# A change to a kernel

A Trainium2 kernel in Tile for eight cores. Each change is traced through the code before it is run; then its result is given, and at the end why.

## The inputs

From the reference program:

~~~python
D_MODEL = 1024
BATCH = 1
SEQ = 512
DEPTH = 2
GRID_W = 64
CTX_LEN = 256
N_DIFF_HEADS = 6
DIFF_HEAD_DIM = 64
DIFF_V_DIM = 2 * DIFF_HEAD_DIM
N_FOURIER_GROUPS = 4
FOURIER_GROUP_DIM = 64
ATTN_QK_W = N_DIFF_HEADS * 2 * DIFF_HEAD_DIM
ATTN_V_W = N_DIFF_HEADS * DIFF_V_DIM
FOURIER_W = N_FOURIER_GROUPS * FOURIER_GROUP_DIM
EVEN_IN_W = 2 * ATTN_QK_W + ATTN_V_W + FOURIER_W
EVEN_MIX_W = ATTN_V_W + FOURIER_W
CONV_K = 3
N_EXPERTS = 16
EC_CAPACITY_FACTOR = 2
D_EXPERT = 1024
ROPE_BASE = 10000.0
Q_BLOCK = 128
EPS = 1e-6
N_EVEN = (DEPTH + 1) // 2
N_ODD = DEPTH // 2
kernel_name = 'hybrid_diffattn_fourier_shortconv_ecmoe_dit'
_drawn_inputs = setup_float32
def setup_float32(seed: int = 0) -> dict:
    key = jax.random.key(0)
    ks = jax.random.split(key, 24)
    def nrm(k, shape, s):
        return jax.random.normal(k, shape, jnp.float32) * s
    D = D_MODEL
    return {
        'x': nrm(ks[0], (BATCH, SEQ, D), 1.0),
        'c': nrm(ks[1], (BATCH, D), 1.0),
        'ctx': nrm(ks[2], (BATCH, CTX_LEN, D), 1.0),
        'c_ctx': nrm(ks[3], (D,), 1.0),
        'ada_w': nrm(ks[4], (DEPTH, D, 6 * D), 0.5 * D ** -0.5),
        'ada_b': nrm(ks[5], (DEPTH, 6 * D), 0.02),
        'norm_mix': 1.0 + nrm(ks[6], (DEPTH, D), 0.02),
        'norm_ffn': 1.0 + nrm(ks[7], (DEPTH, D), 0.02),
        'attn_w_in': nrm(ks[8], (N_EVEN, D, EVEN_IN_W), D ** -0.5),
        'attn_q_norm': 1.0 + nrm(ks[9], (N_EVEN, DIFF_HEAD_DIM), 0.02),
        'attn_k_norm': 1.0 + nrm(ks[10], (N_EVEN, DIFF_HEAD_DIM), 0.02),
        'lam_q1': nrm(ks[11], (N_EVEN, DIFF_HEAD_DIM), 0.1),
        'lam_k1': nrm(ks[12], (N_EVEN, DIFF_HEAD_DIM), 0.1),
        'lam_q2': nrm(ks[13], (N_EVEN, DIFF_HEAD_DIM), 0.1),
        'lam_k2': nrm(ks[14], (N_EVEN, DIFF_HEAD_DIM), 0.1),
        'attn_subln': 1.0 + nrm(ks[15], (N_EVEN, DIFF_V_DIM), 0.02),
        'attn_w_out': nrm(ks[16], (N_EVEN, EVEN_MIX_W, D), EVEN_MIX_W ** -0.5),
        'conv_w_in': nrm(ks[17], (N_ODD, D, 3 * D), D ** -0.5),
        'conv_w': nrm(ks[18], (N_ODD, CONV_K, D), CONV_K ** -0.5),
        'conv_w_out': nrm(ks[19], (N_ODD, D, D), D ** -0.5),
        'router_w': nrm(ks[20], (DEPTH, D, N_EXPERTS), D ** -0.5),
        'moe_w_gate': nrm(ks[21], (DEPTH, N_EXPERTS, D, D_EXPERT), D ** -0.5),
        'moe_w_up': nrm(ks[22], (DEPTH, N_EXPERTS, D, D_EXPERT), D ** -0.5),
        'moe_w_down': nrm(ks[23], (DEPTH, N_EXPERTS, D_EXPERT, D), D_EXPERT ** -0.5),
    }
def setup_float32(seed=0):
    import zlib
    import numpy as np
    out = dict(_drawn_inputs(seed))
    spreads = {}
    factors = {'norm_mix': 4.19,
     'norm_ffn': 6.275,
     'attn_q_norm': 8.0,
     'attn_k_norm': 8.0,
     'lam_k1': 6.627,
     'lam_q2': 7.221,
     'lam_k2': 8.0,
     'attn_subln': 8.0}
    for name, (base, spread) in spreads.items():
        noise = np.random.default_rng([zlib.crc32(name.encode()), seed]).standard_normal(out[name].shape)
        drawn = base * np.exp(spread * noise) if base else spread * noise
        out[name] = __import__('jax').numpy.asarray(drawn.astype(out[name].dtype))
    for name, factor in factors.items():
        out[name] = (out[name] * factor).astype(out[name].dtype)
    return out
def setup_inputs():
    return {k: jnp.asarray(v).astype(jnp.bfloat16) for k, v in setup_float32(0).items()}
~~~

## The kernel

This version passes the check below. Parts that the changes do not touch are left out, as marked.

~~~python
import numpy as np
from concourse import mybir
import concourse.bass as bass
F = mybir.dt
ACT = mybir.ActivationFunctionType
ALU = mybir.AluOpType
AX = mybir.AxisListType
GROUPS = [list(range(8))]
EPS = 1e-6
def input_shard_spec():
    a = ("core_a", "core_b", "hbm")
    return {
        "moe_w_gate": (None, a, None, None),
        "moe_w_up": (None, a, None, None),
        "moe_w_down": (None, a, None, None),
        "ada_w": (None, None, a),
        "ada_b": (None, a),
        "conv_w": (None, None, a),
# ... lines 19 to 25 stand in the diff
    f = inv[d % 16]
    isrow = (d < 32).astype(np.float32)
    sign = np.where((p % 32) < 16, -1.0, 1.0).astype(np.float32)
    r8 = np.arange(8, dtype=np.float32)
    c64 = np.arange(64, dtype=np.float32)
    cr = np.cos(f[:, None] * r8) * isrow[:, None]
    cc = np.cos(f[:, None] * c64) * (1 - isrow)[:, None]
    sr = np.sin(f[:, None] * r8) * (isrow * sign)[:, None]
    sc = np.sin(f[:, None] * c64) * ((1 - isrow) * sign)[:, None]
# ... lines 35 to 41 stand in the diff
    dft = dft.reshape(4, 128, 1024).transpose(1, 0, 2)
    k = np.arange(64)
    a64 = 2 * np.pi * ((k[:, None] * k[None, :]) % 64) / 64
    t64 = np.zeros((8, 64, 64), np.float16)
    for r in range(8):
        j = (r % 2) * 32 + np.arange(32)
        t64[r, :, :32] = np.cos(a64[:, j])
        t64[r, :, 32:] = -np.sin(a64[:, j])
    tok = 4 * p[:, None] + np.arange(4)[None, :]
    oth = (4 * np.arange(128)[None, :] + np.arange(4)[:, None]).reshape(-1)
    import ml_dtypes
    tb = np.where(oth[None, None, :] < tok[:, :, None], -1e-37, 0.0).astype(ml_dtypes.bfloat16)
    return c32, np.ascontiguousarray(dft), t64, tb
def kernel(tc, ins, outs):
# ... lines 56 to 63 left out
    V, S, P, T, Q = nc.vector, nc.scalar, nc.gpsimd, nc.tensor, nc.sync
    pid = nc.partition_id()
    es = contextlib.ExitStack()
    with es:
        cp = es.enter_context(tc.sbuf_pool(name="cp", bufs=1))
        wp = es.enter_context(tc.sbuf_pool(name="wp", bufs=1))
        ps = es.enter_context(tc.psum_pool(name="ps", bufs=1))
        def big(shape, dt, name):
            return ps.tile(shape, dt, name=name, tag="big", bufs=3)
        last = {}
        def chained(q, inst):
            prev = last.get(q)
            if prev is not None:
                tc.add_manual_dep(inst.ins, prev, mybir.DependencyInfo(mybir.DependencyClass.NoSync, mybir.DependencyReason.DATA))
            last[q] = inst.ins.name
            return inst
        def ld(out, in_):
            return chained("q", Q.dma_start(out=out, in_=in_))
        def sml(shape, dt, name):
            return ps.tile(shape, dt, name=name, tag="sml", bufs=2)
        def exchange(jobs, shared):
            with tc.collective(replica_groups=GROUPS, shared_outs=[s[:] for s in shared], sems=len(jobs)) as cc:
                for sem, (o, i, kw, acq) in zip(cc.sems, jobs):
                    inc = cc.remote_dma_broadcast_einops(o, i, remote_sem=sem, **kw)
                    cc.wait_inc(sem, inc, acquire=[acq])
        def col(ap, shape):
            return ap.unsqueeze(2).to_broadcast(shape)
        c32 = cp.tile([128, NC32], F.float32, name="c32")
        rows = cp.tile([32, 128], F.bfloat16, name="rows")
        rows2 = cp.tile([32, 128], F.bfloat16, name="rows2")
        ident_b = cp.tile([128, 128], F.bfloat16, name="ident_b")
        ident_h = cp.tile([128, 128], F.float16, name="ident_h")
        adaw = cp.tile([128, 8, 768], F.bfloat16, name="adaw", tag="adaw")
        adab = cp.tile([1, 2, 768], F.bfloat16, name="adab")
        asrc = ins["ada_w"][0].rearrange("(k p) f -> p k f", p=128)
        ld(rows[0:8], ins["c"][0].rearrange("(k p) -> k p", p=128))
        chained("act0", S.dma_start(out=rows[8:16], in_=ins["c_ctx"][:].rearrange("(k p) -> k p", p=128)))
        for n in range(4):
            ld(adaw[:, 2 * n:2 * n + 2], asrc[:, 2 * n:2 * n + 2])
        chained("act0", S.dma_start(out=rows[16:32], in_=ins["norm_mix"][:].rearrange("l (k p) -> (l k) p", p=128)))
        chained("act0", S.dma_start(out=adab[:], in_=ins["ada_b"][:].unsqueeze(0)))
        S.preload_act_table_set("natural_log_exp_and_others")
        at = tc.sbuf_pool(name="attn", bufs=1)
        A = at.__enter__()
# ... lines 108 to 121 stand in the diff
        mskn, msks = c32[0:4, o0 + 210:o0 + 211], c32[0:4, o0 + 211:o0 + 212]
        V.memset(rows2[:], 0.0)
# ... lines 124 to 140 stand in the diff
        T.transpose(prm_ps[:, 0:32], rows[:], ident_b[0:32, 0:32])
        prm = cp.tile([128, 64], F.float32, name="prm")
        cvec, nmix, nffn = prm[:, 0:16], prm[:, 16:32], prm[:, 32:48]
        gq, gk, subl = prm[:, 48:49], prm[:, 49:50], prm[:, 50:51]
        cw = prm[:, 51:54]
        V.tensor_copy(prm[:, 0:32], prm_ps[:, 0:32])
        sl = cp.tile([128, 16], F.float32, name="sl")
        S.activation(sl[:], cvec, ACT.Exp, scale=-1.0)
# ... lines 149 to 159 left out
        def ada(l, wt, nv):
            ad = sml([128, 6, 2 * nv], F.float32, "ad")
            for k in range(8):
                for j in range(6):
                    T.matmul(ad[:, j], lhsT=wt[:, k, j * 128:(j + 1) * 128], rhs=cv[:, 0:2 * nv, k], start=(k == 0 and j == 0), stop=False, skip_group_check=True)
            for j in range(6):
                T.matmul(ad[:, j], lhsT=adab[0:1, l, j * 128:(j + 1) * 128], rhs=bsel[:, 0:2 * nv], start=False, stop=True, skip_group_check=True)
            adl = cp.tile([128, 6, nv], F.float32, name=f"adl{l}")
            V.tensor_reduce(adl[:], ad[:].rearrange("p j (v h) -> p j v h", h=2), op=ALU.add, axis=AX.X)
            al = cp.tile([128, 8, 6, nv], F.float32, name=f"adall{l}")
            exchange([(al[:], adl[:], dict(repeat="R p j v -> S p R j v"), al[:])], [al])
# ... lines 171 to 183 stand in the diff
        ld_win(2)
        ld(wf[:], wsrc[:, :, bass.ds((pid // 2) * 64 + 2304, 64)])
        ld(t64[:], t64_d[bass.ds(pid, 1)].rearrange("a p f -> (a p) f"))
        ld(rows2[18:19], ins["attn_subln"][:])
        ld(rows2[19:22], ins["conv_w"][0])
        for n, nm in enumerate(["lam_q1", "lam_q2", "lam_k1", "lam_k2"]):
            ld(lamv[:, n], ins[nm][:])
# ... lines 191 to 196 stand in the diff
            if qs[0] == 0:
                wts[l, nm, j] = pool.tile([128, 8, 1024], F.bfloat16, name=f"w{nm}{l}{j}", tag=f"{nm}{j}", bufs=1)
            w = wts[l, nm, j]
            src = ins[nm][l, j].rearrange("(k p) f -> p k f", p=128)
            if gate_src is not None:
                V.tensor_copy(w[0:1, 2 * qs[0], 0:1], gate_src)
            for q in qs:
                ld(w[:, 2 * q:2 * q + 2], src[:, 2 * q:2 * q + 2])
        load_moe(0, 0, WN[0], range(4), wp)
        load_moe(0, 0, WN[1], range(4), wp)
        wo = cp.tile([128, 8, 1024], F.bfloat16, name="wo", tag="wo")
        ld(wo[:, 0:6], ins["attn_w_out"][0, 0:768].rearrange("(k p) f -> p k f", p=128))
# ... lines 209 to 219 stand in the diff
        junk = A.tile([128, 1024], F.bfloat16, name="junk", tag="junk")
        xT = cp.tile([128, 8, 768], F.bfloat16, name="xT", tag="T2")
# ... lines 222 to 389 stand in the diff
        V.tensor_reduce(ls[:], lm[:], op=ALU.add, axis=AX.X)
        S.activation(ls[:], ls[:], ACT.Exp)
        V.tensor_sub(ls[:, 0:1], ls[:, 1:2], ls[:, 0:1])
        V.tensor_scalar_add(ls[:, 0:1], ls[:, 0:1], -0.2)
        lps = sml([128, 1], F.float32, "lps")
        T.matmul(lps[:], lhsT=onesr[:], rhs=ls[:, 0:1], start=True, stop=True)
        neglam = cp.tile([128, 1], F.float32, name="neglam")
        V.tensor_copy(neglam[:], lps[:])
        subl8 = cp.tile([128, 1], F.float32, name="subl8")
        V.tensor_scalar(subl8[:], subl, 0.8, None, op0=ALU.mult)
        oT = cp.tile([128, 512], F.float16, name="oT")
        yF = cp.tile([32, 512], F.float16, name="yF")
        t2_ = A.tile([128, 8, 768], F.float16, name="t2_", tag="T1")
# ... lines 403 to 407 left out
        def pe_scores(*tiles):
            for im in tiles:
                sps[im] = big([128, 1024], F.float32, "sp")
            for o, n in ((0, 512), (512, 256)):
                for x, (qi, ki) in enumerate(((0, 0), (1, 0), (0, 1))):
                    for i, m in tiles:
                        r = slice(m * 64, (m + 1) * 64)
                        chained("pe", T.matmul(sps[i, m][:, o:o + n], lhsT=qhl[r, qi, i * 128:(i + 1) * 128], rhs=khl[r, ki, o:o + n], start=(x == 0), stop=(x == 2)))
        def dve_max(i, m):
            if m == 0:
                sms[i, "nb"] = A.tile([128, 2], F.float32, name="nb", tag="nb", bufs=2)
                sms[i, "sm"] = A.tile([128, 2], F.float32, name="sm", tag="sm", bufs=2)
            nb = sms[i, "nb"]
            chained("dve", V.reduce_max(nb[:, m:m + 1], sps[i, m][:, 0:768], axis=AX.X))
            chained("dve", V.tensor_scalar(nb[:, m:m + 1], nb[:, m:m + 1], nrq[:, i, m:m + 1], None, op0=ALU.mult))
        def act_exp(i, m):
            chained("act", S.activation(a2v[(2 * i + m) % 4], sps[i, m][:, 0:768], ACT.Exp, scale=rq[:, i, m:m + 1],
                                        bias=sms[i, "nb"][:, m:m + 1], accum_out=sms[i, "sm"][:, m:m + 1]))
        def dve_dg(i):
            sm = sms[i, "sm"]
            chained("dve", V.reciprocal(sm[:], sm[:]))
            for m in range(2):
                d0 = (2 * i + m) % 4 * 128
                dgs[i, m] = t2_[:, 6, d0:d0 + 128]
                if m == 0:
                    chained("dve", V.tensor_scalar(dgs[i, m], ident_h[:], sm[:, 0:1], None, op0=ALU.mult))
                else:
                    chained("dve", V.tensor_scalar(dgs[i, m], ident_h[:], sm[:, 1:2], neglam[:], op0=ALU.mult, op1=ALU.mult))
        def pe_probs(i):
            for h in range(2):
                aps = apss[i, h] = sml([128, 3, 128], F.float32, "aps")
# ... lines 439 to 443 left out
        def act_cp(i):
            chained("act", S.copy(aTv(i)[:, 0:3], apss[i, 0][:]))
        def dve_cp(i):
            chained("dve", V.tensor_copy(aTv(i)[:, 3:6], apss[i, 1][:]))
        def pe_pv(i):
            home = sps[i + 2, 1] if i < 2 else big([128, 1024], F.float32, "oo")
            oos[i] = home[:, 768:1024].rearrange("p (a q) -> p a q", a=2)
            for kt in range(6):
                chained("pe", T.matmul(oos[i][:, 0], lhsT=v16[:, kt], rhs=aTv(i)[:, kt], start=(kt == 0), stop=(kt == 5)))
        def act_sq(i):
            osq = orrs[i, "q"] = A.tile([128, 128], F.float16, name="osq", tag="osq", bufs=2)
            chained("act", S.activation(osq[:], oos[i][:, 0], ACT.Square, scale=0.125))
        def pe_ss(i):
            chained("pe", T.matmul(oos[i][:, 1], lhsT=ones_h[:], rhs=orrs[i, "q"][:], start=True, stop=True))
        def act_rs(i):
            orr = orrs[i] = A.tile([128, 128], F.float32, name="orr", tag="orr", bufs=2)
            chained("act", S.activation(orr[:], oos[i][:, 1], ACT.Ln, scale=64.0 / 128, bias=epsc[:]))
            chained("act", S.activation(orr[:], orr[:], ACT.Exp, scale=-0.5))
        def dve_o(i):
            chained("dve", V.scalar_tensor_tensor(oT[:, i * 128:(i + 1) * 128], oos[i][:, 0], subl8[:], orrs[i][:], op0=ALU.mult, op1=ALU.mult))
        def fourier():
            fps = big([32, 512], F.float32, "fps")
            for i in range(4):
                for h in range(2):
                    chained("pe", T.matmul(fps[:], lhsT=z16[:, i, h * 32:(h + 1) * 32], rhs=dft[:, i, h * 512:(h + 1) * 512], start=(i == 0 and h == 0), stop=(i == 3 and h == 1)))
            chained("act", S.mul(yF[:], fps[:], float(1.0 / np.sqrt(512.0 * 64.0))))
        pe_scores((0, 0), (0, 1))
        pe_scores((1, 0))
# ... lines 472 to 479 stand in the diff
        for i in range(4):
            if i < 3:
                act_exp(i + 1, 0)
            dve_dg(i)
            if i < 2:
                pe_scores((i + 2, 0))
            if i > 0:
# ... lines 487 to 493 left out
                pe_scores((i + 2, 1))
                dve_max(i + 2, 0)
            act_cp(i)
            dve_cp(i)
            if i > 0:
                dve_o(i - 1)
            if i == 3:
# ... lines 501 to 506 stand in the diff
        tb = cp.tile([128, 4, 512], F.bfloat16, name="tb")
        ld(tb[:], tb_d[:])
        adaw1 = cp.tile([128, 8, 768], F.bfloat16, name="adaw1", tag="T2")
        asrc1 = ins["ada_w"][1].rearrange("(k p) f -> p k f", p=128)
        for n in range(2):
            ld(adaw1[:, 4 * n:4 * n + 4], asrc1[:, 4 * n:4 * n + 4])
        wc = cp.tile([128, 8, 384], F.bfloat16, name="wc", tag="T3")
        csrc = ins["conv_w_in"][0].rearrange("(k p) f -> p k f", p=128)
        for n in range(3):
            ld(wc[:, :, n * 128:(n + 1) * 128], csrc[:, :, bass.ds(pid * 128 + n * 1024, 128)])
        xoT = cp.tile([128, 8, 64], F.float32, name="xoT")
        tp = sml([128, 8, 64], F.bfloat16, "tpo")
        for k in range(8):
            T.transpose(tp[:, k], xo[:, k * 128:(k + 1) * 128], ident_b[0:64, 0:64])
        S.copy(xoT[:], tp[:])
        wr32 = cp.tile([128, 2, 8, 16], F.float32, name="wr32")
        V.tensor_copy(wr32[:], wrt[:])
        def router_prep(l, ad, nm):
            af = affine(ad, l, 3, 0, "af" + nm, nffn)
            aw = cp.tile([128, 8, 16], F.float32, name="aw" + nm)
            V.tensor_mul(aw[:], wr32[:, l], col(af[:], [128, 8, 16]))
            sp = sml([64, 16], F.float32, "shr")
            for m in range(8):
                T.matmul(sp[:], lhsT=chunk(ad, 3)[:, m:m + 1].to_broadcast([128, 64]), rhs=wr32[:, l, m], start=(m == 0), stop=(m == 7))
            sb = cp.tile([64, 16], F.float32, name="shrb" + nm)
            V.tensor_copy(sb[:], sp[:])
            return af, aw, sb
        rp0 = router_prep(0, ad0, "a")
        at.__exit__(None, None, None)
        B = es.enter_context(tc.sbuf_pool(name="late", bufs=1))
        oTr = cp.tile([128, 8, 64], F.float16, name="oTr")
        yFr = cp.tile([128, 2, 64], F.float16, name="yFr")
# ... lines 539 to 543 left out
        load_moe(0, 1, WN[2], range(4), B, oTr[0:1, 0, 0:1])
        def out_proj(w, rhs_k, gcol, xin, nm, order):
            x1 = cp.tile(B3, F.float32, name="x1" + nm)
            for h in range(2):
                yp = sml([128, 4, 64], F.float32, "yp" + nm)
# ... lines 549 to 552 left out
                for mm in range(4):
                    m = 4 * h + mm
                    V.scalar_tensor_tensor(x1[:, m], yp[:, mm], gcol[:, m:m + 1], xin[:, m], op0=ALU.mult, op1=ALU.add)
            return x1
        def moe(l, x1, rp, sh, gcol, nm, hooks):
            af, aw, shrb = rp
            sqs = B.tile(B3, F.bfloat16, name="nsq", tag="nsq", bufs=1)
            lgm = big([64, 32], F.float32, "lgm")
            lg, ms = lgm[:, 0:16], lgm[:, 16:17]
            htp = big([64, 1024], F.float32, "htp")
            for m in range(8):
                chained("act", S.activation(sqs[:, m], x1[:, m], ACT.Square))
                chained("pe", T.matmul(lg, lhsT=x1[:, m], rhs=aw[:, m], start=(m == 0), stop=(m == 7), skip_group_check=True))
                chained("pe", T.transpose(htp[:, m * 128:(m + 1) * 128], x1[:, m], ident))
            for m in range(8):
                chained("pe", T.matmul(ms, lhsT=sqs[:, m], rhs=mean_b[:, 0:1], start=False, stop=(m == 7), skip_group_check=True))
            r64 = B.tile([64, 1], F.float32, name="r64", tag="r64", bufs=1)
            chained("act", S.activation(r64[:], ms, ACT.Ln, bias=epsc[0:64]))
            chained("act", S.activation(r64[:], r64[:], ACT.Exp, scale=-0.5))
            lgs = B.tile([64, 16], F.float32, name="lgs", tag="lgs", bufs=1)
            chained("dve", V.scalar_tensor_tensor(lgs[:], lg, r64[:], shrb[:], op0=ALU.mult, op1=ALU.add))
            mx = B.tile([64, 1], F.float32, name="mx", tag="mx", bufs=1)
            chained("dve", V.tensor_reduce(mx[:], lgs[:], op=ALU.max, axis=AX.X, negate=True))
            aff = B.tile([64, 16], F.float32, name="aff", tag="aff", bufs=1)
            asum = B.tile([64, 1], F.float32, name="asum", tag="asum", bufs=1)
            chained("act", S.activation(aff[:], lgs[:], ACT.Exp, bias=mx[:], accum_out=asum[:]))
            hm = B.tile([64, 1024], F.float16, name="hm", tag="hm", bufs=1)
            chained("act", S.mul(hm[:, 512:1024], htp[:, 512:1024], r64[:]))
            chained("act", S.preload_act_table_set("silu_and_others"))
            chained("dve", V.reciprocal(asum[:], asum[:]))
            chained("dve", V.tensor_scalar(aff[:], aff[:], asum[:], None, op0=ALU.mult))
            chained("dve", V.tensor_scalar_mul(hm[:, 0:512], htp[:, 0:512], r64[:]))
            acol = B.tile([128, 4, 2], F.float32, name="acol", tag="acol", bufs=1)
            hall = B.tile([128, 4, 1024], F.float16, name="hall", tag="X1", bufs=1)
# ... lines 587 to 591 left out
            for j in range(2):
                ar = sml([128, 4, 128], F.float32, "ar")
                ars.append(ar)
                for i in range(4):
                    chained("pe", T.transpose(ar[:, i], acol[:, i, j:j + 1].to_broadcast([128, 128]), ident))
            rank = B.tile([128, 4, 2], F.float32, name="rank", tag="rank", bufs=1)
            cj = B.tile([128, 512], F.bfloat16, name="cj", tag="cj", bufs=1)
            sel = B.tile([128, 4, 2, 64], F.float16, name="sel", tag="sel", bufs=1)
            selg = B.tile([128, 4, 2, 64], F.float16, name="selg", tag="selg", bufs=1)
            xg = big([128, 8, 128], F.float32, "xg")
            for i in range(4):
                for j in range(2):
                    chained("dve", V.scalar_tensor_tensor(cj[:], ars[j][:].rearrange("p a q -> p (a q)"), acol[:, i, j:j + 1], tb[:, i],
                                                          op0=ALU.subtract, op1=ALU.is_gt, accum_out=rank[:, i, j:j + 1]))
                chained("dve", V.tensor_tensor(sel[:, i], iota.unsqueeze(1).to_broadcast([128, 2, 64]), col(rank[:, i], [128, 2, 64]), op=ALU.is_equal))
# ... lines 607 to 609 left out
            P.tensor_mul(selg[:].rearrange("p i j s -> p (i j) s"), sel[:].rearrange("p i j s -> p (i j) s"),
                         col(acol[:].rearrange("p i j -> p (i j)"), [128, 8, 64]))
            xg16 = B.tile([128, 8, 128], F.float16, name="xg16", tag="xg16", bufs=1)
            for m in range(4):
                chained("dve", V.tensor_scalar(xg16[:, m], xg[:, m], af[:, m:m + 1], sh[:, m:m + 1], op0=ALU.mult, op1=ALU.add))
                chained("act", S.activation(xg16[:, m + 4], xg[:, m + 4], ACT.Identity, scale=af[:, m + 4:m + 5], bias=sh[:, m + 4:m + 5]))
            hooks["gather"](xg16)
            act = B.tile([128, 2, 8, 64], F.float16, name="act", tag="act", bufs=1)
            for j in range(2):
                gu = big([128, 2, 2, 4, 64], F.float32, "gu")
                w2 = [wts[l, WN[0], j], wts[l, WN[1], j]]
# ... lines 621 to 657 left out
            for pr in range(4):
# ... lines 659 to 663 left out
                i_ = cps[:].rearrange("p m (s t) -> p m s t", s=8)
# ... lines 665 to 762 left out
        tp = sml([64, 1024], F.bfloat16, "otp")
# ... lines 764 to 775 left out
~~~

## The check

Each version is built for the chip and then run in the instruction-level simulator with its race detector on. The run must end, and the outputs must be finite and agree with the reference within bounds. A version can fail by a data race, a semaphore race, a deadlock, NaN or inf, wrong values, a read of memory that it has not written, or a refusal by the build. The simulator fills memory that was never written with NaN and refuses most reads of bytes that still belong to an earlier tile. Tile gives a tile its slot at its first write; tiles of one tag take their slots in the order in which the code first writes them, while other ready work may be reordered; a deadlock over slots is found when the kernel is built.

## Change 1, to the kernel above

~~~diff
--- before.py
+++ after.py
@@ -19,7 +19,6 @@
     }
 def _tables():
     p = np.arange(128)
-    ident = np.eye(128, dtype=np.float32)
     block = (p[:, None] // 64 == p[None, :] // 64).astype(np.float32)
     inv = 10000.0 ** (-np.arange(16, dtype=np.float32) / 16)
     d = p % 64
@@ -35,7 +34,7 @@
     sel2 = np.stack([(p < 64), (p >= 64)], 1).astype(np.float32)
     iota = np.broadcast_to(np.arange(64, dtype=np.float32), (128, 64))
     masks = np.stack([p == 3, p == 1], 1).astype(np.float32)
-    c32 = np.concatenate([ident, block, cr, cc, sr, sc, sel2, iota, masks], 1).astype(np.float32)
+    c32 = np.concatenate([block, cr, cc, sr, sc, sel2, iota, masks], 1).astype(np.float32)
     t = np.arange(512)
     ang = 2 * np.pi * ((t[:, None] * t[None, :]) % 512) / 512
     dft = np.concatenate([np.cos(ang), np.sin(ang)], 1).astype(np.float16)
@@ -108,14 +107,13 @@
         xs = A.tile([128, 6, 1024], F.bfloat16, name="xs", tag="T1")
         xsrc = ins["x"][0].rearrange("(i p) d -> p i d", p=128)
         ld(xs[:, 0:2], xsrc[:, 0:2])
-        ld(xs[:, 2:4], xsrc[:, 2:4])
         win = cp.tile([128, 8, 384], F.bfloat16, name="win", tag="T3")
         wf = A.tile([128, 8, 64], F.bfloat16, name="wf")
         t64 = A.tile([64, 64], F.float16, name="t64")
         xo = A.tile([64, 1024], F.bfloat16, name="xo")
         lamv = cp.tile([1, 4, 64], F.bfloat16, name="lamv")
-        ident, block = c32[:, 0:128], c32[:, 128:256]
-        o0 = 256
+        block = c32[:, 0:128]
+        o0 = 128
         cr, cc_, sr, sc_ = (c32[:, o0:o0 + 8], c32[:, o0 + 8:o0 + 72], c32[:, o0 + 72:o0 + 80], c32[:, o0 + 80:o0 + 144])
         sel2 = c32[:, o0 + 144:o0 + 146]
         iota = c32[:, o0 + 146:o0 + 210]
@@ -124,17 +122,18 @@
         epsc = cp.tile([128, 1], F.float32, name="epsc")
         V.memset(epsc[:], EPS)
         idf = A.tile([128, 128], F.float32, name="idf", tag="nhi")
+        ident_ = cp.tile([128, 128], F.float32, name="ident")
+        ident = ident_[:]
         P.iota(idf[:], pattern=[[1, 128]], base=0, channel_multiplier=-1, allow_small_or_imprecise_dtypes=True)
         V.tensor_scalar(ident_b[:], idf[:], 0.0, None, op0=ALU.is_equal)
         V.tensor_scalar(ident_h[:], idf[:], 0.0, None, op0=ALU.is_equal)
+        V.tensor_scalar(ident, idf[:], 0.0, None, op0=ALU.is_equal)
         mean_b = cp.tile([128, 128], F.bfloat16, name="mean_b")
         V.memset(mean_b[:], 1.0 / 1024)
         ones_h = cp.tile([128, 128], F.float16, name="ones_h")
         V.memset(ones_h[:], 1.0)
         onesr = cp.tile([1, 128], F.float32, name="onesr")
         V.memset(onesr[:], 1.0)
-        ones4 = cp.tile([128, 4], F.float32, name="ones4")
-        V.memset(ones4[:], 1.0)
         epsw = cp.tile([4, 128], F.bfloat16, name="epsw")
         V.memset(epsw[:], 0.25 * 64 * EPS)
         prm_ps = sml([128, 64], F.bfloat16, "prm_ps")
@@ -171,13 +170,14 @@
             return al[:].rearrange("p R j v -> p (R j) v"), adl
         ad0, adl0 = ada(0, adaw, 2)
         wsrc = ins["attn_w_in"][0].rearrange("(k p) f -> p k f", p=128)
-        V.tensor_copy(win[0:1, 0, 128:129], adl0[0:1, 0, 0:1])
+        V.tensor_copy(xs[0:1, 2, 0:1], adl0[0:1, 0, 0:1])
         def ld_win(n):
             ld(win[:, :, n * 128:(n + 1) * 128], wsrc[:, :, bass.ds(pid * 128 + n * 768, 128)])
+        ld(xs[:, 2:4], xsrc[:, 2:4])
         ld_win(1)
         ld(c32[:], c32_d[:])
+        ld(xs[:, 4:6], ins["ctx"][0].rearrange("(i p) d -> p i d", p=128))
         ld_win(0)
-        ld(xs[:, 4:6], ins["ctx"][0].rearrange("(i p) d -> p i d", p=128))
         ld(rows2[0:16], ins["norm_ffn"][:].rearrange("l (k p) -> (l k) p", p=128))
         for r, nm in ((16, "attn_q_norm"), (17, "attn_k_norm")):
             ld(rows2[r:r + 1].rearrange("a (b c) -> a b c", b=2), ins[nm][:].unsqueeze(1).to_broadcast([1, 2, 64]))
@@ -191,6 +191,9 @@
         ld(xo[:], ins["x"][0, bass.ds(pid * 64, 64), :])
         dft = cp.tile([128, 4, 1024], F.float16, name="dft", tag="adaw")
         ld(dft[:], dft_d[:])
+        s1 = wp.tile([128, 4096], F.float32, name="s1", tag="moe_w_down0", bufs=1)
+        s2 = wp.tile([128, 4096], F.float32, name="s2", tag="moe_w_up1", bufs=1)
+        s3 = wp.tile([128, 4096], F.float32, name="s3", tag="moe_w_gate1", bufs=1)
         wts = {}
         WN = ("moe_w_gate", "moe_w_up", "moe_w_down")
         def load_moe(l, j, nm, qs, pool, gate_src=None):
@@ -209,11 +212,17 @@
         ld(wo[:, 6:8], ins["attn_w_out"][0, 768:1024].rearrange("(p u) f -> p u f", u=2))
         wrt = cp.tile([128, 2, 8, 16], F.bfloat16, name="wrt")
         ld(wrt[:], ins["router_w"][:].rearrange("l (k p) e -> p l k e", p=128))
-        load_moe(0, 1, WN[0], range(4), wp)
-        load_moe(0, 1, WN[1], range(4), wp)
-        load_moe(0, 0, WN[2], range(4), wp)
         def chunk(a, c, v=0):
             return a[:, c * 8:(c + 1) * 8, v]
+        def pe(*a_, **k_):
+            return chained("pe", T.matmul(*a_, **k_))
+        def act(*a_, **k_):
+            return chained("act", S.activation(*a_, **k_))
+        def affine(src, l, c_sh, v, nm, which, mul=1.0):
+            a = cp.tile([128, 8], F.float32, name=nm)
+            V.tensor_scalar(a[:], chunk(src, c_sh + 1, v), 1.0, mul, op0=ALU.add, op1=ALU.mult)
+            V.tensor_mul(a[:], a[:], which[:, l * 8:(l + 1) * 8])
+            return a
         ssq = A.tile([128, 6], F.float32, name="ssq")
         rsx = A.tile([128, 6], F.float32, name="rsx")
         nrx = A.tile([128, 6], F.float32, name="nrx")
@@ -222,168 +231,219 @@
         nrow4 = A.tile([4, 768], F.bfloat16, name="nrow4")
         n2row = A.tile([4, 768], F.bfloat16, name="n2row")
         nhi = A.tile([4, 768], F.bfloat16, name="nhi", tag="nhi")
-        nps = big([128, 1024], F.float32, "nps")
-        def token_stats(a, b):
-            S.activation(ssq[:, a:b], ssq[:, a:b], ACT.Ln, scale=1.0 / 1024, bias=epsc[:])
-            S.activation(nrx[:, a:b], ssq[:, a:b], ACT.Exp, scale=0.5)
-            S.activation(rsx[:, a:b], ssq[:, a:b], ACT.Exp, scale=-0.5)
-            for i in range(a, b):
-                dg = A.tile([128, 128], F.float32, name="dg", tag="dg", bufs=2)
-                V.tensor_scalar_mul(dg[:], ident_b[:], nrx[:, i:i + 1])
-                T.matmul(nps[0:4, i * 128:(i + 1) * 128], lhsT=ones4[:], rhs=dg[:], start=True, stop=True)
-            n = slice(a * 128, b * 128)
-            V.tensor_copy(nhi[:, n], nps[0:4, n])
-            V.scalar_tensor_tensor(nrow4[:, n], nhi[:, n], mskn, nps[0:4, n], op0=ALU.mult, op1=ALU.subtract)
-            S.activation(n2row[:, n], nps[0:4, n], ACT.Square)
-        for i in range(6):
-            S.activation(junk[:], xs[:, i], ACT.Square, accum_out=ssq[:, i:i + 1])
-            tp = sml([128, 8, 128], F.bfloat16, "tp")
-            for k in range(8):
-                T.transpose(tp[:, k], xs[:, i, k * 128:(k + 1) * 128], ident_b[:])
-            V.tensor_copy(xT[:, :, i * 128:(i + 1) * 128], tp[:])
-            if i == 3:
-                token_stats(0, 4)
-        token_stats(4, 6)
-        def affine(src, l, c_sh, v, nm, which, mul=1.0):
-            a = cp.tile([128, 8], F.float32, name=nm)
-            V.tensor_scalar(a[:], chunk(src, c_sh + 1, v), 1.0, mul, op0=ALU.add, op1=ALU.mult)
-            V.tensor_mul(a[:], a[:], which[:, l * 8:(l + 1) * 8])
-            return a
-        ax = affine(ad0, 0, 0, 0, "ax", nmix)
-        ac = affine(ad0, 0, 0, 1, "ac", nmix)
         sh4 = A.tile([128, 2, 8, 4], F.bfloat16, name="sh4")
-        for v in range(2):
-            V.tensor_copy(sh4[:, v], col(chunk(ad0, 0, v), [128, 8, 4]))
-            V.tensor_sub(sh4[:, v, :, 2], chunk(ad0, 0, v), sh4[:, v, :, 0])
         whi = A.tile([128, 8, 384], F.bfloat16, name="whi", tag="T4")
         wlo = A.tile([128, 8, 384], F.bfloat16, name="wlo", tag="T5")
         wvx = A.tile([128, 8, 192], F.float16, name="wvx")
         wvc = A.tile([128, 8, 128], F.float16, name="wvc")
-        for k in range(8):
-            S.mul(whi[:, k, 0:128], win[:, k, 128:256], ax[:, k:k + 1])
-            V.scalar_tensor_tensor(wlo[:, k, 0:128], win[:, k, 128:256], ax[:, k:k + 1], whi[:, k, 0:128], op0=ALU.mult, op1=ALU.subtract)
-        for k in range(8):
-            S.mul(whi[:, k, 128:256], win[:, k, 0:128], ax[:, k:k + 1])
-            V.scalar_tensor_tensor(wlo[:, k, 128:256], win[:, k, 0:128], ax[:, k:k + 1], whi[:, k, 128:256], op0=ALU.mult, op1=ALU.subtract)
-        for k in range(8):
-            S.mul(whi[:, k, 256:384], win[:, k, 128:256], ac[:, k:k + 1])
-            V.scalar_tensor_tensor(wlo[:, k, 256:384], win[:, k, 128:256], ac[:, k:k + 1], whi[:, k, 256:384], op0=ALU.mult, op1=ALU.subtract)
-        wfT = A.tile([64, 8, 128], F.bfloat16, name="wfT", tag="junk")
-        tp = sml([64, 8, 128], F.bfloat16, "tpf")
-        for k in range(8):
-            T.transpose(tp[:, k], wf[:, k], ident_b[:])
-        S.copy(wfT[:], tp[:])
-        gp = sml([128, 8, 64], F.float32, "gp")
-        for k in range(8):
-            T.matmul(gp[:, k], lhsT=wfT[:, k], rhs=t64[:], start=True, stop=True)
-        G = A.tile([128, 8, 64], F.float16, name="G")
-        S.copy(G[:], gp[:])
-        for k in range(8):
-            P.tensor_scalar(wvx[:, k, 0:128], win[:, k, 256:384], ax[:, k:k + 1], None, op0=ALU.mult)
-            P.tensor_scalar(wvx[:, k, 128:192], G[:, k], ax[:, k:k + 1], None, op0=ALU.mult)
-        for k in range(8):
-            P.tensor_scalar(wvc[:, k], win[:, k, 256:384], ac[:, k:k + 1], None, op0=ALU.mult)
-        cosT = A.tile([128, 8, 64], F.float32, name="cosT")
-        sinT = A.tile([128, 8, 64], F.float32, name="sinT")
-        P.tensor_tensor(cosT[:], col(cr, [128, 8, 64]), cc_.unsqueeze(1).to_broadcast([128, 8, 64]), op=ALU.add)
-        P.tensor_tensor(sinT[:], col(sr, [128, 8, 64]), sc_.unsqueeze(1).to_broadcast([128, 8, 64]), op=ALU.add)
-        cosT, sinT = cosT[:].rearrange("p a b -> p (a b)"), sinT[:].rearrange("p a b -> p (a b)")
-        t1_ = A.tile([128, 2, 1280], F.float32, name="qksq", tag="T1")
+        t1_ = s2[:, 0:2560].rearrange("p (a b) -> p a b", a=2)
         qk, sq = t1_[:, 0], t1_[:, 1]
         srow4 = A.tile([4, 832], F.bfloat16, name="srow4")
-        shi = A.tile([4, 832], F.bfloat16, name="shi", tag="nhi")
+        shi = A.tile([4, 832], F.bfloat16, name="shi")
+        rkf = s3[:, 0:1536].rearrange("p (a b) -> p a b", a=2)
+        rk, kf = rkf[:, 0], rkf[:, 1]
+        rt = s1[:, 2048:3584].rearrange("p (a b) -> p a b", a=3)
+        khl = A.tile([128, 2, 768], F.float16, name="khl", tag="khl")
+        qhl = A.tile([128, 2, 512], F.bfloat16, name="qhl")
+        wtmp = [s1[:, 1024 * n:1024 * n + 1024].rearrange("p (a b) -> p a b", a=8) for n in range(2)]
+        rq = A.tile([128, 4, 2], F.float32, name="rq")
+        nrq = A.tile([128, 4, 2], F.float32, name="nrq")
+        shuf = [(i + 16) % 32 for i in range(32)]
+        cosf, sinf = s2[:, 2560:3072], s2[:, 3072:3584]
+        cosT, sinT = (t_.rearrange("p (a b) -> p a b", a=8) for t_ in (cosf, sinf))
+        v16 = A.tile([128, 6, 128], F.float16, name="v16")
+        z16 = A.tile([128, 4, 64], F.float16, name="z16")
         kp = big([128, 1024], F.float32, "kp")
-        qp = big([128, 512], F.float32, "qp")
         swp = big([128, 1024], F.float32, "swp")
-        def proj(dst, n0, n, wc):
-            for hl, w in ((0, whi), (1, wlo)):
-                for k in range(8):
-                    T.matmul(dst, lhsT=w[:, k, wc:wc + 128], rhs=xT[:, k, n0:n0 + n], start=(hl == 0 and k == 0), stop=False)
+        qs = big([128, 1024], F.float32, "qs")
+        qp, ssk = qs[:, 0:512], qs[:, 512:1024]
+        def xt(i):
+            tp = sml([128, 8, 128], F.bfloat16, "tp")
+            for k in range(8):
+                chained("pe", T.transpose(tp[:, k], xs[:, i, k * 128:(k + 1) * 128], ident_b[:]))
+            chained("dve", V.tensor_copy(xT[:, :, i * 128:(i + 1) * 128], tp[:]))
+        def square(i):
+            act(junk[:], xs[:, i], ACT.Square, accum_out=ssq[:, i:i + 1])
+        def norms(a, b):
+            act(ssq[:, a:b], ssq[:, a:b], ACT.Ln, scale=1.0 / 1024, bias=epsc[:])
+            act(nrx[:, a:b], ssq[:, a:b], ACT.Exp, scale=0.5)
+        def norm_rows(a, b):
+            nps = sml([4, (b - a) * 128], F.float32, "nps")
+            for i in range(a, b):
+                pe(nps[:, (i - a) * 128:(i - a + 1) * 128], lhsT=nrx[:, i:i + 1].to_broadcast([128, 4]), rhs=ident, start=True, stop=True)
+            return nps
+        def norm_out(nps, a, b):
+            n = slice(a * 128, b * 128)
+            chained("act", S.copy(nhi[:, n], nps[:]))
+            chained("dve", V.scalar_tensor_tensor(nrow4[:, n], nhi[:, n], mskn, nps[:], op0=ALU.mult, op1=ALU.subtract))
+        def norm_sq(nps, a, b):
+            act(n2row[:, a * 128:b * 128], nps[:], ACT.Square)
+        def wmul(eng, q, tmp, src, a):
+            for h in range(2):
+                k = slice(4 * h, 4 * h + 4)
+                chained(q, eng.tensor_tensor(tmp[:, k], src[:, k], col(a[:, k], [128, 4, 128]), op=ALU.mult))
+        def whi_(tmp, c, h):
+            k = slice(4 * h, 4 * h + 4)
+            chained("act", S.copy(whi[:, k, c:c + 128], tmp[:, k]))
+        def wlo_(eng, q, tmp, c):
+            for h in range(2):
+                k = slice(4 * h, 4 * h + 4)
+                chained(q, eng.tensor_tensor(wlo[:, k, c:c + 128], tmp[:, k], whi[:, k, c:c + 128], op=ALU.subtract))
+        def proj(dst, w, n0, n, wc, first):
+            for k in range(8):
+                pe(dst, lhsT=w[:, k, wc:wc + 128], rhs=xT[:, k, n0:n0 + n], start=(first and k == 0), stop=False)
         def shift(dst, n0, n, s0):
-            T.matmul(dst, lhsT=srow4[:, s0:s0 + 128], rhs=nrow4[:, n0:n0 + n], start=False, stop=True)
-        def evac(a, n, src, g):
-            S.mul(qk[:, a:a + n], src, g)
-            S.activation(sq[:, a:a + n], src, ACT.Square)
+            pe(dst, lhsT=srow4[:, s0:s0 + 128], rhs=nrow4[:, n0:n0 + n], start=False, stop=True)
         def srows(v, o, w0, w1):
             for k in range(8):
-                T.matmul(swp[0:4, o:o + w1 - w0], lhsT=sh4[:, v, k], rhs=win[:, k, w0:w1], start=(k == 0), stop=(k == 7))
-        def srows_out(a, b):
-            S.copy(shi[:, a:b], swp[0:4, a:b])
-            V.scalar_tensor_tensor(srow4[:, a:b], shi[:, a:b], msks, swp[0:4, a:b], op0=ALU.mult, op1=ALU.subtract)
+                pe(swp[0:4, o:o + w1 - w0], lhsT=sh4[:, v, k], rhs=win[:, k, w0:w1], start=(k == 0), stop=(k == 7))
+        def srows_out(a, b, src):
+            chained("act", S.copy(shi[:, a:b], src))
+            chained("dve", V.scalar_tensor_tensor(srow4[:, a:b], shi[:, a:b], msks, src, op0=ALU.mult, op1=ALU.subtract))
+        def sums(dst, a, n):
+            pe(dst, lhsT=block, rhs=sq[:, a:a + n], start=True, stop=False)
+            pe(dst, lhsT=epsw[:], rhs=n2row[:, a:a + n], start=False, stop=True)
+        def rinv(dst, src, scale):
+            act(dst, src, ACT.Ln, scale=scale)
+            act(dst, dst, ACT.Exp, scale=-0.5)
+        def dve(i_):
+            return chained("dve", i_)
+        def pool(i_):
+            return chained("pool", i_)
+        for i in range(2):
+            xt(i)
+            square(i)
+        for i in range(2, 4):
+            xt(i)
+            square(i)
+        norms(0, 4)
+        nps0 = norm_rows(0, 4)
+        ax = affine(ad0, 0, 0, 0, "ax", nmix)
+        wmul(V, "dve", wtmp[0], win[:, :, 128:256], ax)
+        ac = affine(ad0, 0, 0, 1, "ac", nmix)
+        for v in range(2):
+            dve(V.tensor_copy(sh4[:, v], col(chunk(ad0, 0, v), [128, 8, 4])))
+            dve(V.tensor_sub(sh4[:, v, :, 2], chunk(ad0, 0, v), sh4[:, v, :, 0]))
+        wmul(P, "pool", wtmp[1], win[:, :, 128:256], ac)
+        whi_(wtmp[0], 0, 0)
+        whi_(wtmp[0], 0, 1)
+        wlo_(V, "dve", wtmp[0], 0)
+        proj(kp[:, 0:512], whi, 0, 512, 0, True)
+        srows(0, 128, 128, 256)
+        norm_out(nps0, 0, 4)
+        square(4)
+        srows_out(128, 256, swp[0:4, 128:256])
+        norm_sq(nps0, 0, 4)
+        proj(kp[:, 0:512], wlo, 0, 512, 0, False)
+        shift(kp[:, 0:512], 0, 512, 128)
+        pool(P.tensor_tensor(cosT, col(cr, [128, 8, 64]), cc_.unsqueeze(1).to_broadcast([128, 8, 64]), op=ALU.add))
+        pool(P.tensor_tensor(sinT, col(sr, [128, 8, 64]), sc_.unsqueeze(1).to_broadcast([128, 8, 64]), op=ALU.add))
         prm_p2 = sml([128, 32], F.bfloat16, "prm_p2")
-        T.transpose(prm_p2[:], rows2[:], ident_b[0:32, 0:32])
-        V.tensor_copy(prm[:, 32:54], prm_p2[:, 0:22])
-        proj(kp[:, 0:512], 0, 512, 0)
-        srows(0, 0, 0, 384)
-        srows(1, 512, 128, 384)
-        srows_out(0, 384)
-        srows_out(512, 768)
-        shift(kp[:, 0:512], 0, 512, 128)
-        evac(0, 512, kp[:, 0:512], gk)
-        proj(qp[:], 0, 512, 128)
-        shift(qp[:], 0, 512, 0)
-        evac(768, 512, qp[:], gq)
-        ssk = big([128, 1024], F.float32, "ssk")
-        def sums(a, n):
-            T.matmul(ssk[:, a:a + n], lhsT=block, rhs=sq[:, a:a + n], start=True, stop=False)
-            T.matmul(ssk[:, a:a + n], lhsT=epsw[:], rhs=n2row[:, a:a + n], start=False, stop=True)
-        proj(kp[:, 512:768], 512, 256, 256)
+        chained("pe", T.transpose(prm_p2[:], rows2[:], ident_b[0:32, 0:32]))
+        dve(V.tensor_copy(prm[:, 32:54], prm_p2[:, 0:22]))
+        wmul(V, "dve", wtmp[0], win[:, :, 0:128], ax)
+        whi_(wtmp[1], 256, 0)
+        whi_(wtmp[1], 256, 1)
+        xt(4)
+        xt(5)
+        whi_(wtmp[0], 128, 0)
+        act(sq[:, 0:512], kp[:, 0:512], ACT.Square)
+        whi_(wtmp[0], 128, 1)
+        wlo_(V, "dve", wtmp[0], 128)
+        chained("act", S.mul(qk[:, 0:512], kp[:, 0:512], gk))
+        proj(qp, whi, 0, 512, 128, True)
+        sums(ssk, 0, 512)
+        rinv(rk[:, 0:512], ssk, 1.0 / 64)
+        srows(0, 0, 0, 128)
+        srows(1, 512, 128, 256)
+        def rope(a, dst, tmp):
+            pool(P.tensor_mul(dst, qk[:, a:a + 512], cosf))
+            dve(V.stream_shuffle(tmp, qk[:, a:a + 512], shuf))
+            dve(V.tensor_mul(tmp, tmp, sinf))
+            return lambda: dve(V.tensor_add(dst, dst, tmp))
+        add_k = rope(0, kf[:, 0:512], rt[:, 0])
+        wlo_(V, "dve", wtmp[1], 256)
+        srows_out(0, 128, swp[0:4, 0:128])
+        srows_out(512, 640, swp[0:4, 512:640])
+        square(5)
+        norms(4, 6)
+        proj(qp, wlo, 0, 512, 128, False)
+        shift(qp, 0, 512, 0)
+        nps1 = norm_rows(4, 6)
+        pool(P.tensor_tensor(wvx[:, :, 0:128], win[:, :, 256:384], col(ax[:], [128, 8, 128]), op=ALU.mult))
+        add_k()
+        dve(V.tensor_mul(kf[:, 0:512], kf[:, 0:512], rk[:, 0:512]))
+        norm_out(nps1, 4, 6)
+        norm_sq(nps1, 4, 6)
+        chained("act", S.mul(qk[:, 768:1280], qp, gq))
+        qf = rt[:, 2]
+        add_q = rope(768, qf, rt[:, 1])
+        act(sq[:, 768:1280], qp, ACT.Square)
+        chained("act", S.copy(khl[:, 0, 0:512], kf[:, 0:512]))
+        proj(kp[:, 512:768], whi, 512, 256, 256, True)
+        proj(kp[:, 512:768], wlo, 512, 256, 256, False)
         shift(kp[:, 512:768], 512, 256, 512)
-        sums(0, 512)
-        evac(512, 256, kp[:, 512:768], gk)
-        srv = sml([4, 64], F.float32, "srv")
-        for k in range(8):
-            T.matmul(srv[:], lhsT=sh4[:, 0, k], rhs=G[:, k], start=(k == 0), stop=(k == 7))
-        S.copy(shi[:, 384:448], srv[:])
-        V.scalar_tensor_tensor(srow4[:, 384:448], shi[:, 384:448], msks, srv[:], op0=ALU.mult, op1=ALU.subtract)
-        sums(512, 256)
-        rkf = cp.tile([128, 2, 768], F.float32, name="rkf", tag="T3")
-        rk, kf = rkf[:, 0], rkf[:, 1]
-        for a, b in ((0, 512), (512, 768)):
-            S.activation(rk[:, a:b], ssk[:, a:b], ACT.Ln, scale=1.0 / 64)
-            S.activation(rk[:, a:b], rk[:, a:b], ACT.Exp, scale=-0.5)
-        ssq_ps = ssk[:, 768:776].rearrange("p (a b) -> p a b", a=4)
+        srows(0, 256, 256, 384)
+        srows(1, 640, 256, 384)
+        act(sq[:, 512:768], kp[:, 512:768], ACT.Square)
+        chained("act", S.mul(qk[:, 512:768], kp[:, 512:768], gk))
+        skc = sml([128, 272], F.float32, "skc")
+        ssq_ps = skc[:, 256:264].rearrange("p (a b) -> p a b", a=4)
+        sums(skc[:, 0:256], 512, 256)
         for i in range(4):
-            T.matmul(ssq_ps[:, i], lhsT=sq[:, 768 + i * 128:768 + (i + 1) * 128], rhs=sel2, start=True, stop=False)
-            T.matmul(ssq_ps[:, i], lhsT=n2row[:, i * 128:(i + 1) * 128], rhs=epsw[:, 0:2], start=False, stop=True)
-        rq = A.tile([128, 4, 2], F.float32, name="rq")
-        nrq = A.tile([128, 4, 2], F.float32, name="nrq")
-        S.activation(rq[:], ssq_ps, ACT.Ln)
-        S.activation(rq[:], rq[:], ACT.Exp, scale=-0.5)
-        V.tensor_scalar(nrq[:], rq[:], -1.0, None, op0=ALU.mult)
-        shuf = [(i + 16) % 32 for i in range(32)]
-        rt = A.tile([128, 3, 512], F.float32, name="rt", tag="T4")
-        khl = A.tile([128, 2, 768], F.float16, name="khl", tag="T5")
-        qhl = A.tile([128, 2, 512], F.bfloat16, name="qhl")
-        def rope(a, dst, tmp):
-            V.stream_shuffle(tmp, qk[:, a:a + 512], shuf)
-            P.tensor_mul(dst, qk[:, a:a + 512], cosT)
-            V.tensor_mul(tmp, tmp, sinT)
-            V.tensor_add(dst, dst, tmp)
-        rope(0, kf[:, 0:512], rt[:, 0])
-        V.tensor_mul(kf[:, 0:512], kf[:, 0:512], rk[:, 0:512])
-        S.copy(khl[:, 0, 0:512], kf[:, 0:512])
-        V.tensor_sub(khl[:, 1, 0:512], kf[:, 0:512], khl[:, 0, 0:512])
-        qf = rt[:, 2]
-        rope(768, qf, rt[:, 1])
-        S.copy(qhl[:, 0], qf)
-        V.tensor_sub(qhl[:, 1], qf, qhl[:, 0])
-        V.tensor_mul(kf[:, 512:768], qk[:, 512:768], rk[:, 512:768])
-        S.copy(khl[:, 0, 512:768], kf[:, 512:768])
-        V.tensor_sub(khl[:, 1, 512:768], kf[:, 512:768], khl[:, 0, 512:768])
-        v16 = A.tile([128, 6, 128], F.float16, name="v16")
-        z16 = A.tile([128, 4, 64], F.float16, name="z16")
-        def v_proj(i):
-            vp = sml([128, 192], F.float32, "vp")
-            n = 192 if i < 4 else 128
-            w = wvx if i < 4 else wvc
-            s0 = 256 if i < 4 else 640
+            pe(ssq_ps[:, i], lhsT=sq[:, 768 + i * 128:768 + (i + 1) * 128], rhs=sel2, start=True, stop=False)
+            pe(ssq_ps[:, i], lhsT=n2row[:, i * 128:(i + 1) * 128], rhs=epsw[:, 0:2], start=False, stop=True)
+        dve(V.tensor_sub(khl[:, 1, 0:512], kf[:, 0:512], khl[:, 0, 0:512]))
+        add_q()
+        rinv(rk[:, 512:768], skc[:, 0:256], 1.0 / 64)
+        chained("act", S.copy(qhl[:, 0], qf))
+        dve(V.tensor_mul(kf[:, 512:768], qk[:, 512:768], rk[:, 512:768]))
+        dve(V.tensor_sub(qhl[:, 1], qf, qhl[:, 0]))
+        chained("act", S.copy(khl[:, 0, 512:768], kf[:, 512:768]))
+        dve(V.tensor_sub(khl[:, 1, 512:768], kf[:, 512:768], khl[:, 0, 512:768]))
+        rinv(rq[:], ssq_ps, 1.0)
+        dve(V.tensor_scalar(nrq[:], rq[:], -1.0, None, op0=ALU.mult))
+        act(rsx[:], ssq[:], ACT.Exp, scale=-0.5)
+        srows_out(256, 384, swp[0:4, 256:384])
+        srows_out(640, 768, swp[0:4, 640:768])
+        pool(P.tensor_tensor(wvc[:], win[:, :, 256:384], col(ac[:], [128, 8, 128]), op=ALU.mult))
+        def v_proj(h):
+            vp = sml([128, 3, 128], F.float32, "vp")
+            for j in range(3):
+                i = 3 * h + j
+                w, s0 = (wvx, 256) if i < 4 else (wvc, 640)
+                for k in range(8):
+                    pe(vp[:, j], lhsT=xT[:, k, i * 128:(i + 1) * 128], rhs=w[:, k, 0:128], start=(k == 0), stop=False)
+                pe(vp[:, j], lhsT=nrow4[:, i * 128:(i + 1) * 128], rhs=srow4[:, s0:s0 + 128], start=False, stop=True)
+                chained("act", S.mul(v16[:, i], vp[:, j], rsx[:, i:i + 1]))
+        def z_proj():
+            wfT = A.tile([64, 8, 128], F.bfloat16, name="wfT", tag="junk")
+            tp = sml([64, 8, 128], F.bfloat16, "tpf")
             for k in range(8):
-                chained("pe", T.matmul(vp[:, 0:n], lhsT=xT[:, k, i * 128:(i + 1) * 128], rhs=w[:, k, 0:n], start=(k == 0), stop=False))
-            chained("pe", T.matmul(vp[:, 0:n], lhsT=nrow4[:, i * 128:(i + 1) * 128], rhs=srow4[:, s0:s0 + n], start=False, stop=True))
-            chained("act", S.mul(v16[:, i], vp[:, 0:128], rsx[:, i:i + 1]))
-            if i < 4:
-                chained("act", S.mul(z16[:, i], vp[:, 128:192], rsx[:, i:i + 1]))
+                chained("pe", T.transpose(tp[:, k], wf[:, k], ident_b[:]))
+            chained("act", S.copy(wfT[:], tp[:]))
+            gp = sml([128, 8, 64], F.float32, "gp")
+            for k in range(8):
+                pe(gp[:, k], lhsT=wfT[:, k], rhs=t64[:], start=True, stop=True)
+            G = A.tile([128, 8, 64], F.float16, name="G")
+            chained("act", S.copy(G[:], gp[:]))
+            pool(P.tensor_tensor(wvx[:, :, 128:192], G[:], col(ax[:], [128, 8, 64]), op=ALU.mult))
+            return G
+        def z_rows(G):
+            srv = sml([4, 64], F.float32, "srv")
+            for k in range(8):
+                pe(srv[:], lhsT=sh4[:, 0, k], rhs=G[:, k], start=(k == 0), stop=(k == 7))
+            srows_out(384, 448, srv[:])
+        def z_out():
+            zp = sml([128, 4, 64], F.float32, "zp")
+            for i in range(4):
+                for k in range(8):
+                    pe(zp[:, i], lhsT=xT[:, k, i * 128:(i + 1) * 128], rhs=wvx[:, k, 128:192], start=(k == 0), stop=False)
+                pe(zp[:, i], lhsT=nrow4[:, i * 128:(i + 1) * 128], rhs=srow4[:, 384:448], start=False, stop=True)
+                chained("act", S.mul(z16[:, i], zp[:, i], rsx[:, i:i + 1]))
+        load_moe(0, 1, WN[0], range(4), wp)
+        load_moe(0, 1, WN[1], range(4), wp)
+        load_moe(0, 0, WN[2], range(4), wp)
         lm = cp.tile([1, 2, 64], F.float32, name="lm")
         V.tensor_mul(lm[:], lamv[:, 0:2], lamv[:, 2:4])
         ls = cp.tile([1, 2], F.float32, name="ls")
@@ -472,8 +532,8 @@
         dve_max(0, 0)
         act_exp(0, 0)
         dve_max(0, 1)
-        for i in range(6):
-            v_proj(i)
+        v_proj(0)
+        v_proj(1)
         act_exp(0, 1)
         pe_scores((1, 1))
         dve_max(1, 0)
@@ -501,6 +561,11 @@
                 fourier()
             pe_pv(i)
             act_sq(i)
+            if i == 0:
+                Gz = z_proj()
+            if i == 1:
+                z_rows(Gz)
+                z_out()
         pe_ss(3)
         act_rs(3)
         dve_o(3)
~~~

### Trace

1. The diff in order.
 - `_tables`: `ident` leaves the concatenation; c32 is now block 128, cr 8, cc 64, sr 8, sc 64, sel2 2, iota 64, masks 2.
 - Set-up: `ld(xs[:, 2:4]...)` moves; `block` and `o0` shift; `ident` becomes a cp tile built from `idf`; `ones4` goes.
 - After `ada`: the gate copy now writes `xs[0:1, 2, 0:1]`; the ctx load moves before `ld_win(0)`.
 - `s1`, `s2`, `s3` enter wp under tags moe_w_down0, moe_w_up1, moe_w_gate1; three `load_moe` calls move behind the attention front.
 - The front is rewritten: big tiles kp, swp, qs; sml tiles nps, tp, prm_p2, skc; chains "pe", "act", "dve", "pool".
 - `v_proj(0)`, `v_proj(1)` replace six calls; `z_proj`, `z_rows`, `z_out` enter the loop at i = 0 and 1.

2. Do the c32 indices agree? With `o0 = 128`: cr at 128, cc at 136, sr at 200, sc at 208 to 272, sel2 272, iota 274 to 338, masks 338 and 339. The concatenation gives width 340, the same offsets. `NC32` is defined in left-out lines, so its agreement cannot be read.

3. Who writes `ident` before its first read? `V.tensor_scalar(ident, idf[:], 0.0, None, op0=ALU.is_equal)` writes all 128×128 floats. `idf` shares tag nhi with `nhi`, first written in `norm_out`, after the three reads of `idf`. `shi` has left that tag, so `nhi` stays live while `shi` is written. No stale reader remains.

4. The gate: `V.tensor_copy(xs[0:1, 2, 0:1], adl0...)` writes one bf16 element, and `ld(xs[:, 2:4], xsrc[:, 2:4])` then covers it. Tile tracks the write-after-write, so the load waits and overwrites the element. Later loads follow on chain "q", and none feeds `adl0`; adab and the adaw parts are queued earlier.

5. Do s1..s3 fit and release? Each is 4096×4 = 16384 bytes per partition; a weight tile is 8×1024×2 = 16384. s1 holds wtmp at 0:1024 and 1024:2048, rt at 2048:3584. s2 holds qk 0:1280, sq 1280:2560, cosf 2560:3072, sinf 3072:3584. s3 holds rk 0:768, kf 768:1536. No views overlap. The moved `load_moe(0, 1, ...)` and `load_moe(0, 0, WN[2], ...)` are written after the last readers: rt[:, 2] in the `qhl[:, 1]` subtraction, sq in the ssq_ps matmuls, kf in the last khl subtraction. The weights therefore follow the scratch in each tag, and all earlier "q" loads can proceed.

6. Space elsewhere: khl 3072, shi 1664 and ident 512 are added; cosT and sinT 4096, dg 1024, ones4 16 and c32's 512 go. T4, T5 and T3 keep 6144; T1 stays at least 12288 for xs. The total does not grow.

7. Can the sml slots deadlock? First-write order: prm_ps, ad, four tp, nps0, prm_p2, tp4, tp5, nps1, skc, lps, vp0, vp1. tp4 takes nps0's slot; its last reader `norm_sq(nps0, 0, 4)` is written before `xt(4)`. tp5 takes prm_p2's, read by the dve copy before it. nps1 needs tp4's, skc needs tp5's, lps needs nps1's after `norm_sq(nps1, 4, 6)`, vp0 needs skc's after both `rinv` calls or lps's after the copy to `neglam`. In the loop tpf and gp come after act_cp(0) and dve_cp(0) have read the aps pair; srv and zp come after those of trip 1. Every waiter stands later in the code than its releaser, and the chains follow code order, so no backward edge is formed.

8. The big slots: kp, swp, qs fill all three, two banks each; scores (0,0), (0,1), (1,0) take them over. Final readers of kp (`qk[:, 512:768]`), swp (`srows_out(640, 768, ...)`) and qs (`act(sq[:, 768:1280], qp...)`) all precede.

9. Can a start flag destroy an open sum? The Trainium skill's PSUM page says a first matmul clears written-bits over its whole 2 KiB bank. kp[:, 0:512] is open through whi, srows, wlo and shift; srows goes to swp, another bank. qp stays open while `sums(ssk, ...)` runs; qp is bank 0 of qs and ssk bank 1. skc is one bank: the sums over 0:256 close before ssq_ps starts at 256, and the four ssq groups each close before the next. In swp bank 0 the groups 128:256, 0:128, 256:384 are sequential; bank 1 has 512:640 then 640:768. vp slices j = 0, 1, 2 and zp slices 0..3 each close first. Cleared bits leave finished data intact, so the sums survive.

10. PSUM collisions: ACT reads vp[:, j] while PE wants j+1 in the same bank. Tile serialises two engines on one bank of a tensor; the same covers skc and zp. Pool touches only SBUF: win, ax, ac, wtmp, cosT, qk, G, wvx, wvc. This closes.

11. First-read check on srow4. The K shift reads 128:256 after `srows_out(128, 256, ...)`; Q reads 0:128 after its own; ctx K reads 512:640 after the third; `v_proj` reads 256:384 and 640:768 after the last pair; `z_out` reads 384:448 after `z_rows`. nrow4 512:768 comes from `norm_out(nps1, 4, 6)` before the ctx shift. n2row 512:768 precedes `sums(skc...)`. rsx is written from ssq over all six columns after both Ln passes, before `v_proj`. z16 is complete at i = 1, before `fourier` at i = 3. gk comes from the prm_p2 copy before the multiply by gk.

12. wtmp[0] reuse: first K, then Q. `whi_(wtmp[0], 0, h)` and `wlo_(V, "dve", wtmp[0], 0)` read it before `wmul(V, "dve", wtmp[0], win[:, :, 0:128], ax)`; tile tracking gives the cross-engine wait. whi columns 0, 128, 256 hold K, Q, ctx K, as `proj` takes them.

13. Values: nps row is nrx broadcast to four columns times ident, which picks nrx of token q in column q, as ones4 with a diagonal did. rope keeps cos·x plus shuffled x·sin; only the add is deferred, and add_k precedes the product with rk. v_proj(1) runs i = 3 with wvx and 4, 5 with wvc. wfT takes junk's slot after square(5).

14. Operands: a fp32 broadcast stationary already appears as `chunk(ad, 3)[:, m:m + 1].to_broadcast([128, 64])`; outputs stay at most 512 columns. Function-level `act` is shadowed only inside `moe`, where `chained("act", ...)` uses a string.

15. The riskiest access is the weight load into the s1..s3 slots; the release after all accessors, with the loads written last, closes it. Remaining doubt lies in `NC32` and the four chains. The forecast is a pass.

Verdict before the run: it passes the check (chance of passing: 80 in 100).

### Result

The version passed the check.

## Why change 1 passed

A near version deadlocked:

~~~text
concourse.bass_interp.DeadlockException: Deadlock detected!
Tile shi_287 (needed by I-385, InstTensorCopy from kernel.py::301) is waiting for a slot of tag 'nhi' of pool 'attn' (bufs=1); all of that tag's slots are held by nhi_280.
If the tiles on a line above must be live at the same time, raise bufs= for their tag or give some of them another tag.
Core 0, ins I-386, InstTensorScalarPtr from kernel.py::302 deadlocked waiting for instruction I-385, InstTensorCopy from kernel.py::301 to complete in instruction I-386
Core 0, ins I-387, InstActivation from kernel.py::220 deadlocked waiting for instruction I-385, InstTensorCopy from kernel.py::301 to start in instruction I-387
[cut]
~~~

From that version to this one:

~~~diff
--- before.py
+++ after.py
@@ -240,5 +240,5 @@
         qk, sq = t1_[:, 0], t1_[:, 1]
         srow4 = A.tile([4, 832], F.bfloat16, name="srow4")
-        shi = A.tile([4, 832], F.bfloat16, name="shi", tag="nhi")
+        shi = A.tile([4, 832], F.bfloat16, name="shi")
         rkf = s3[:, 0:1536].rearrange("p (a b) -> p a b", a=2)
         rk, kf = rkf[:, 0], rkf[:, 1]
~~~

The version could most easily have broken at the one-slot tag `nhi` of pool `attn`. `nhi` is written in `norm_out` by `chained("act", S.copy(nhi[:, n], nps[:]))`, and that helper runs twice: `norm_out(nps0, 0, 4)` and, much later, `norm_out(nps1, 4, 6)`. Between the two stands `srows_out(128, 256, swp[0:4, 128:256])`, whose first instruction, `chained("act", S.copy(shi[:, a:b], src))`, is the first write of `shi`.

In the near version `shi` carried `tag="nhi"`. It needed the slot while `nhi` still had accesses to come, and the "act" chain puts the next write of `nhi` behind the `shi` copy. So the copy waits for a release that needs instructions queued behind itself. The message names this: `shi_287` waits for tag 'nhi', held by `nhi_280`, and the subtraction after the copy and an activation wait on I-385 in turn; by the line numbers of the diff, line 220 is the `return` of `act`.

The passing line is `shi = A.tile([4, 832], F.bfloat16, name="shi")`. Its default tag is its own, so the two live ranges may overlap. The rule, as Tile works and as the message shows: tiles of one tag share its `bufs` slots, and a slot is released only after all accessors of its holder.

On a chip. No chip run of this version is shown, and a pass in the simulator leaves that open.

The trace in hindsight. The forecast was right. Step 3 decided it: "`shi` has left that tag, so `nhi` stays live while `shi` is written." Its reads of `idf` also recount to three.

Step 7 agrees with the printed code; whether left-out lines hold further sml tiles cannot be read, so its list rests partly on them. Two lists are short, without harm to their conclusions. Step 5 gives the ssq_ps matmuls for `s2`, whose last reader is the multiply of `qk[:, 512:768]` into `kf`, still written before the loads. Step 10 omits `kf`, `rt`, `sinT` and the `c32` views from what Pool touches, and all of them lie in SBUF.

Step 2 left `NC32` open and step 15 the four chains; the run settles both. Step 15 named the weight load into the scratch slots as riskiest, whereas the near version broke at the tag that step 3 closed.

To carry over. When a rewrite interleaves a helper's calls on one in-order chain, check for each single-slot tag that the holder's last access is written before the next tile's first write; two calls of `norm_out` around the first call of `srows_out` keep both tiles live.
